# A change to a kernel

A Trainium2 kernel in Tile. Each change is traced through the code before it is run; then its result is given, and at the end why.

## The inputs

From the reference program:

~~~python
D_MODEL = 1024
BATCH = 1
SEQ = 2048
DEPTH = 1
CHUNK = 64
N_META = 16
N_MIXERS = 4
NORM_EPS = 1e-6
S5_GROUP = 16
S5_GROUPS = D_MODEL // S5_GROUP
S5_STATE = 64
S5_DT_MIN = 1e-3
S5_DT_MAX = 1e-1
RG_WIDTH = (4 * D_MODEL // 3) // 64 * 64
RG_BLOCKS = 16
RG_BLOCK = RG_WIDTH // RG_BLOCKS
RG_CONV = 4
RG_C = 8.0
SB_HEADS = 16
SB_HEAD_DIM = D_MODEL // SB_HEADS
SB_QBLOCK = 128
HG_HEADS = 8
HG_HEAD_DIM = D_MODEL // HG_HEADS
HG_BLOCK = math.gcd(CHUNK, N_META)
D_FF = (8 * D_MODEL // 3 + 127) // 128 * 128
FFN_CONV = 3
kernel_name = 'hybrid_streaming_encoder'
_first_inputs = setup_inputs
_narrow_inputs = setup_inputs
~~~

The reference program's inputs, by name, type and shape:

~~~text
x: float32 [1, 2048, 1024]
meta_tokens: float32 [16, 1024]
norm_mix: float32 [1, 1024]
norm_ffn: float32 [1, 1024]
s5_w_in: float32 [1, 1024, 1024]
s5_lam_re: float32 [1, 64, 64]
s5_lam_im: float32 [1, 64, 64]
s5_log_dt: float32 [1, 64]
s5_b_re: float32 [1, 64, 64, 16]
s5_b_im: float32 [1, 64, 64, 16]
s5_c_re: float32 [1, 64, 16, 64]
s5_c_im: float32 [1, 64, 16, 64]
s5_d: float32 [1, 1024]
s5_w_glu: float32 [1, 1024, 2048]
rg_w_in: float32 [0, 1024, 2688]
rg_conv_w: float32 [0, 4, 1344]
rg_conv_b: float32 [0, 1344]
rg_w_a: float32 [0, 16, 84, 84]
rg_b_a: float32 [0, 1344]
rg_w_i: float32 [0, 16, 84, 84]
rg_b_i: float32 [0, 1344]
rg_lambda: float32 [0, 1344]
rg_w_out: float32 [0, 1344, 1024]
sb_w_qkv: float32 [0, 1024, 3072]
sb_q_norm: float32 [0, 64]
sb_k_norm: float32 [0, 64]
sb_w_out: float32 [0, 1024, 1024]
hg_w_in: float32 [0, 1024, 4096]
hg_gamma: float32 [1, 1024]
hg_o_norm: float32 [0, 1024]
hg_w_out: float32 [0, 1024, 1024]
ffn_w_up: float32 [1, 1024, 5632]
ffn_conv_w: float32 [1, 3, 5632]
ffn_conv_b: float32 [1, 5632]
ffn_w_down: float32 [1, 2816, 1024]
~~~

## The kernel

This version passes the check below. Parts that the changes do not touch are left out, as marked.

~~~python
import itertools
import math
from contextlib import ExitStack
import concourse.bass as bass
import concourse.tile as tile
from concourse import mybir
from concourse.masks import make_identity
from concourse._compat import with_exitstack
F16 = mybir.dt.float16
F32 = mybir.dt.float32
AF = mybir.ActivationFunctionType
ALU = mybir.AluOpType
P = 128
D = 1024
DK = 8
T = 16
NCB = 8
G = 8
FF = 2816
NF = 22
EPS = 1e-6
WS = 16.0
YS = 0.25
GS = 64.0
AS = 1.0 / 16.0
def _split(v, bits):
    m, e = math.frexp(v)
    return math.ldexp(math.floor(m * 2.0 ** bits), e - bits)
TWO_PI = 2.0 * math.pi
# ... lines 30 to 32 left out
RND = 1.5 * 2.0 ** 23
PI_IN = 3.1415925
@with_exitstack
def tile_kernel(ctx: ExitStack, tc: tile.TileContext, x, meta, norm_mix, norm_ffn, w_in, lam_re, lam_im, log_dt,
                b_re, b_im, c_re, c_im, d_skip, w_glu, w_up, conv_w, conv_b, w_down, out):
    nc = tc.nc
    V, A, PE, PO, SY = nc.vector, nc.scalar, nc.tensor, nc.gpsimd, nc.sync
    x3 = x[0].rearrange("(k t) d -> t k d", t=T)
    o3 = out[0].rearrange("(k t) d -> t k d", t=T)
    const = ctx.enter_context(tc.tile_pool(name="const", bufs=1))
    dram = ctx.enter_context(tc.tile_pool(name="dram", bufs=1, space=bass.MemoryType.DRAM))
    ident = const.tile([P, P], F32, name="ident")
    make_identity(nc, ident)
    mhalf = const.tile([P, 1], F32, name="mhalf")
    V.memset(mhalf, -0.5)
    gains = const.tile([P, 16], F32, name="gains")
    cwt = const.tile([P, 4, 44], F32, name="cwt")
    yd = dram.tile([T, P, D], F32, name="yd")
    ymd = dram.tile([P, 2, NCB], F32, name="ymd")
    h1d = dram.tile([T, P, D], F32, name="h1d")
    hd = [dram.tile([8, 64, 28 * P], F16, name=f"hd{i}") for i in range(2)]
    wcd = dram.tile([231, P, 2, 512], F16, name="wcd")
    def rstd_of(pool, ss, n, nm):
        ms = pool.tile([P, 1], F32, tag="ms", bufs=4, name=f"ms{nm}")
        PO.tensor_scalar(ms[:n], ss[:n], 1.0 / D, EPS, op0=ALU.mult, op1=ALU.add)
        r = pool.tile([P, 1], F32, tag="rs", bufs=4, name=f"rs{nm}")
        PO.tensor_tensor(r[:n], ms[:n], mhalf[:n], op=ALU.pow)
        return r
    def mm3(ps, sh, sl, mh, ml, first, last):
        PE.matmul(out=ps, lhsT=sh, rhs=mh, start=first, stop=False)
        PE.matmul(out=ps, lhsT=sh, rhs=ml, start=False, stop=False)
        PE.matmul(out=ps, lhsT=sl, rhs=mh, start=False, stop=last)
    ctx.enter_context(tc.manual_schedule())
    psum = ctx.enter_context(tc.tile_pool(name="psum", bufs=2, space=bass.MemoryType.PSUM))
    cl = ctx.enter_context(ExitStack())
    big = cl.enter_context(tc.tile_pool(name="big", bufs=1))
    gl = cl.enter_context(tc.tile_pool(name="gl", bufs=1))
    wg, yT, gps, wg_eng = [], {}, {}, [PO]
    def alloc_wg():
        wg.extend(big.tile([P, DK, 2 * D], F16, tag=f"big{i}", name=f"wg{i}") for i in range(2))
    def split_wg(i, pool, tag, bufs):
        dk, hh = divmod(i, 2)
        cs_ = slice(D * hh, D * hh + D)
        st = pool.tile([P, D], F32, tag=tag, bufs=bufs, name=f"gst{dk}_{hh}")
        PO.dma_start(out=st, in_=w_glu[0, dk * P:(dk + 1) * P, cs_])
        yield
        if wg_eng[0] is V:
            V.tensor_scalar(wg[0][:, dk, cs_], st, GS, None, op0=ALU.mult)
            V.scalar_tensor_tensor(wg[1][:, dk, cs_], st, GS, wg[0][:, dk, cs_], op0=ALU.mult, op1=ALU.subtract)
        else:
            A.activation(st, st, AF.Copy, scale=GS)
            A.copy(wg[0][:, dk, cs_], st)
            PO.tensor_tensor(wg[1][:, dk, cs_], st, wg[0][:, dk, cs_], op=ALU.subtract)
    yts = {}
    def tile_of_step(n):
        return n // 2 + 8 * (n % 2)
    def load_y(t, tile_of, d0=0, d1=DK):
        yts[t] = tile_of("yt", [P, D], F32, f"yt{t}_{d0}")
        SY.dma_start(out=yts[t][:, 0:P * (d1 - d0)], in_=yd[tile_of_step(t), :, P * d0:P * d1])
    def prep_y(t, tile_of, d0=0, d1=DK, eng=A):
        w = P * (d1 - d0)
        if t not in yT:
            yT[t] = gl.tile([P, 2, DK, P], F16, tag="yT", bufs=2, name=f"yT_{t}")
        yt = yts.pop(t)
        yh = [tile_of("yh", [P, D], F16, f"yh{t}_{d0}_{i}") for i in range(2)]
        if eng is A:
            A.activation(yh[0][:, 0:w], yt[:, 0:w], AF.Copy, scale=YS)
        else:
            V.tensor_scalar(yh[0][:, 0:w], yt[:, 0:w], YS, None, op0=ALU.mult)
        V.scalar_tensor_tensor(yh[1][:, 0:w], yt[:, 0:w], YS, yh[0][:, 0:w], op0=ALU.mult, op1=ALU.subtract)
        for i in range(2):
            SY.dma_start_transpose(out=yT[t][:, i, d0:d1], in_=yh[i][:, 0:w])
    def glu_mm(t, d0=0, d1=DK):
        if t not in gps:
            tags = ("u", "u", "v", "v") if t % 2 == 0 else ("t", "t", "y", "y")
            gps[t] = [psum.tile([P, 512], F32, tag=tags[i], name=f"g{t}_{i}") for i in range(4)]
        for dk in range(d0, d1):
            for (a, b) in ((0, 0), (0, 1), (1, 0)):
                for o in range(4):
                    PE.matmul(out=gps[t][o], lhsT=yT[t][:, a, dk], rhs=wg[b][:, dk, 512 * o:512 * o + 512],
                              start=(dk == 0 and a + b == 0), stop=(dk == DK - 1 and a == 1))
    with ExitStack() as c2:
        ld = c2.enter_context(tc.tile_pool(name="ld", bufs=2, side="right"))
        s5 = c2.enter_context(tc.tile_pool(name="s5", bufs=1, side="right"))
        hnT = [big.tile([P, DK, T, P], F16, tag=f"big{i}", name=f"hnT{i}") for i in range(2)]
        hmT = [big.tile([P, DK, T], F16, name=f"hmT{i}") for i in range(2)]
        hl = s5.tile([P, 2, 2, D], F16, tag="yf", name="hl")
        junk = s5.tile([P, D], F32, tag="Toep", name="junk")
        xslots = {}
        def load_x(r, eng):
            if r == T:
                xt = s5.tile([P, D], F32, tag="tmp", name="xm")
            elif r < 3 or r >= 13:
                tag, bufs = (("S", 2), ("S", 2), ("Z", 1))[r if r < 3 else r - 13]
                xt = s5.tile([P, D], F32, tag=tag, bufs=bufs, name=f"xt{r}")
            else:
                if r % 2:
                    tag, bufs = (("Win", 1), ("CA", 2), ("CA", 2), ("U", 2), ("U", 2))[(r - 3) // 2]
                    xslots[r // 2] = s5.tile([P, 2, D], F32, tag=tag, bufs=bufs, name=f"xs{r}")
                xt = xslots[(r - 1) // 2 if r % 2 == 0 else r // 2][:, 1 - r % 2]
            n = P if r < T else T
            eng.dma_start(out=xt[:n], in_=x3[T - 1 - r] if r < T else meta)
            return xt
        def norm_a(r, xt):
            n = P if r < T else T
            ss = ld.tile([P, 1], F32, tag="ss", bufs=4, name=f"ss{r}")
            A.activation(junk[:n], xt[:n], AF.Square, accum_out=ss[:n])
            return rstd_of(ld, ss, n, f"a{r}")
        def norm_b(r, xt, rs):
            n = P if r < T else T
            hi, lo = hl[:n, r % 2, 0], hl[:n, r % 2, 1]
            A.activation(hi, xt[:n], AF.Copy, scale=rs[:n])
            V.scalar_tensor_tensor(lo, xt[:n], rs[:n], hi, op0=ALU.mult, op1=ALU.subtract)
            for t, s in zip(hnT if r < T else hmT, (hi, lo)):
                SY.dma_start_transpose(out=t[:, :, r, :] if r < T else t, in_=s)
        NG = NCB * G
        pre = s5.tile([P, NG, T + 1], F32, name="pre")
        pim = s5.tile([P, NG, T + 1], F32, name="pim")
        coef = s5.tile([P, 4, NG], F32, name="coef")
        asc = s5.tile([P, 7, 2, 32], F32, name="asc")
        sgn = s5.tile([P, 1], F32, name="sgn")
        eye = s5.tile([P, T], F32, name="eye")
        ddg = s5.tile([P, NCB, T], F32, name="ddg")
        def setup_load():
            gst = ld.tile([16, P], F32, tag="gst", bufs=1, name="gst")
            SY.dma_start(out=gst[0:8], in_=norm_mix[0].rearrange("(a p) -> a p", p=P))
            SY.dma_start(out=gst[8:16], in_=norm_ffn[0].rearrange("(a p) -> a p", p=P))
            return gst
        def setup(gst):
            tg = psum.tile([P, 512], F32, tag="t", name="tg")
            PE.transpose(out=tg[:, 0:16], in_=gst, identity=ident[:16, :16])
            V.tensor_scalar(gains[:, 0:8], tg[:, 0:8], WS, None, op0=ALU.mult)
            V.tensor_copy(gains[:, 8:16], tg[:, 8:16])
        def zero_kd():
            zero = ld.tile([P, 7 * T], F32, tag="zero", bufs=1, name="zero")
            V.memset(zero, 0.0)
            for i in range(2):
                SY.dma_start(out=kd[i].rearrange("h g x -> (h g) x")[:, 0:7 * T], in_=zero)
        def params():
            V.memset(sgn[0:64], 1.0)
            V.memset(sgn[64:128], -1.0)
            lst = ld.tile([64, 2, 2, 64], F32, tag="lst", bufs=1, name="lst")
# ... lines 175 to 177 left out
            ldt = ld.tile([64, 1], F32, tag="ldt", bufs=1, name="ldt")
            A.dma_start(out=ldt, in_=log_dt.rearrange("a g -> g a"))
            def tmp(nm):
                t = ld.tile([P, NG], F32, tag=f"q_{nm}", bufs=1, name=f"q_{nm}")
                return t
            ee, mag, n, s, hs, co, abm = (tmp(v) for v in ("ee", "mag", "n", "s", "hs", "co", "abm"))
            V.memset(ee, math.e)
            dt = ld.tile([64, 1], F32, tag="dt", bufs=1, name="dt")
# ... lines 186 to 188 left out
            zst = ld.tile([64, 2, 2, 64], F32, tag="zst", bufs=1, name="zst")
            V.tensor_scalar(zst, lst, dt, None, op0=ALU.mult)
            yield
            lam = ld.tile([P, 4, NG], F32, tag="lam", bufs=1, name="lam")
            tl = psum.tile([P, 4, NG], F32, tag="t", name="tl")
            for j, src in enumerate((lst, zst)):
                for i in range(2):
                    PE.transpose(out=tl[:, 2 * j + i], in_=src[:, i].rearrange("g c p -> g (c p)"),
                                 identity=ident[:64, :64])
            V.tensor_copy(lam, tl)
            lr, li, z, an = (lam[:, i] for i in range(4))
            dcol = ld.tile([P, NCB], F32, tag="dcol", bufs=1, name="dcol")
            SY.dma_start(out=dcol, in_=d_skip[0].rearrange("(cb c) -> c cb", c=P))
            yield
            for i in range(16):
                PO.tensor_tensor(mag[:, 4 * i:4 * i + 4], ee[:, 4 * i:4 * i + 4], z[:, 4 * i:4 * i + 4], op=ALU.pow)
                if i % 2:
                    yield
            V.tensor_reduce(eye, ident.rearrange("p (g h) -> p h g", h=T), axis=mybir.AxisListType.X, op=ALU.add)
            V.tensor_scalar(n, an, 1.0 / TWO_PI, RND, op0=ALU.mult, op1=ALU.add)
            V.tensor_tensor(ddg, dcol.unsqueeze(2).to_broadcast([P, NCB, T]),
# ... lines 210 to 246 left out
            while m < T:
# ... lines 248 to 251 left out
                w = [s5.tile([P, 2, NG, 8], F32, tag="wit", bufs=2, name=f"pw{m}_{i}") for i in range(2)]
# ... lines 253 to 261 left out
            ta = psum.tile([P, 512], F32, tag="t", name="ta")
# ... lines 263 to 268 left out
            for l in range(6):
                r0, i0 = asc[:, l, 0], asc[:, l, 1]
                t3 = ld.tile([P, 32], F32, tag="t3", bufs=1, name=f"t3_{l}")
                t4 = ld.tile([P, 32], F32, tag="t4", bufs=1, name=f"t4_{l}")
# ... lines 273 to 278 left out
        kd = [dram.tile([T, G, 23 * T], F32, name=f"kd{i}") for i in range(2)]
        ud = [dram.tile([T, P, P + 1], F32, name=f"ud{i}") for i in range(3)]
        wv = w_in[0].rearrange("(dk p) n -> p dk n", p=P)
        wt, U = {}, {}
        def load_win(cb):
            if 0 < cb < 3:
                st = s5.tile([P, DK, P], F32, tag="wit", bufs=2, name=f"wst{cb}")
            else:
                st = ld.tile([P, DK, P], F32, tag="wst", bufs=1, name=f"wst{cb}")
            SY.dma_start(out=st, in_=wv[:, :, cb * P:(cb + 1) * P])
            return st
        def split_win(cb, st):
            wp = ld.tile([P, 2, DK, 16, 8], F16, tag="win", bufs=3, name=f"win{cb}")
            ws = [wp[:, i] for i in range(2)]
            for dk in range(DK):
                src = st[:, dk].rearrange("p (g h) -> p h g", h=16)
                (V.tensor_scalar(ws[0][:, dk], src, gains[:, dk:dk + 1], None, op0=ALU.mult) if cb in (1, 2) else A.activation(ws[0][:, dk], src, AF.Copy, scale=gains[:, dk:dk + 1]))
                V.scalar_tensor_tensor(ws[1][:, dk], src, gains[:, dk:dk + 1], ws[0][:, dk], op0=ALU.mult,
                                       op1=ALU.subtract)
                yield
            wt[cb] = [t.rearrange("p dk h g -> p dk (h g)") for t in ws]
        um = {}
        ump = {}
        def emit_u_meta(cbs):
            ps = psum.tile([P, len(cbs), T], F32, tag="t", name=f"um{cbs[0]}")
            for i, cb in enumerate(cbs):
                wh, wl = wt[cb]
                for dk in range(DK):
                    mm3(ps[:, i], wh[:, dk], wl[:, dk], hmT[0][:, dk], hmT[1][:, dk], dk == 0, dk == DK - 1)
                ump[cb] = ps[:, i]
        def evict_u_meta(cb):
            um[cb] = s5.tile([P, T], F32, tag="um", bufs=3, name=f"ums{cb}")
            A.activation(um[cb], ump.pop(cb)[:, ::-1], AF.Copy, scale=1.0 / WS)
# ... lines 312 to 314 left out
        def emit_u(cb, q, part=None, w=1, tag=0, dks=range(DK)):
            wh, wl = wt[cb]
            if (cb, q) not in ups:
                ups[cb, q] = psum.tile([P, 4, P], F32, tag=utags[tag], name=f"u{cb}_{q}")
            ps = ups[cb, q]
            r = slice(0, 4) if part is None else slice(part, part + w)
            rr = slice(4 * q + r.start, 4 * q + r.stop)
            for dk in dks:
                mm3(ps[:, r], wh[:, dk], wl[:, dk], hnT[0][:, dk, rr], hnT[1][:, dk, rr], dk == 0, dk == DK - 1)
        def evict_u(cb, q):
            if cb not in um:
                if cb not in ump:
                    emit_u_meta([cb])
                evict_u_meta(cb)
            tag = "us" if cb > 2 or len(done) > 11 else ("us", "us", "sta", "stb")[len(done) % 4]
            us = s5.tile([P, 4, P + 1], F32, tag=tag, bufs=2 if tag == "us" else 1, name=f"us{cb}_{q}")
            PO.tensor_copy(us[:, :, 0:1], um[cb][:, 4 * q:4 * q + 4].unsqueeze(2))
            A.activation(us[:, :, 1:P + 1], ups.pop((cb, q)), AF.Copy, scale=1.0 / WS)
            SY.dma_start(out=ud[cb % 3][4 * q:4 * q + 4].rearrange("r c k -> c r k"), in_=us)
            done.add((cb, q))
        def load_u(cb):
            U[cb] = s5.tile([P, 2, G, P + 1], F32, tag="U", bufs=2, name=f"U{cb}")
            for f in range(2):
                SY.dma_start(out=U[cb][:, f], in_=ud[cb % 3][8 * f:8 * f + 8].rearrange(
                    "r (h g) k -> (r h) g k", g=G))
        Win, CA, Toep, Bb, Z, S, WI, CS, KS = {}, {}, {}, {}, {}, {}, {}, {}, {}
        def load_bc(cb, eng=PO):
            gs = slice(G * cb, G * cb + G)
            xs = []
            for i in range(2):
                t = s5.tile([P, G, T], F32, tag=f"X{i}", name=f"X{i}_{cb}")
                for c, b in enumerate((b_re, b_im) if i == 0 else (b_im, b_re)):
                    eng.dma_start(out=t[64 * c:64 * c + 64], in_=b[0, gs].rearrange("g p h -> p g h"))
                xs.append(t)
            ct = s5.tile([P, 3, 64], F32, tag="ct", name=f"ct{cb}")
            for i, cc in enumerate((c_re, c_im, c_re)):
                eng.dma_start(out=ct[:, i], in_=cc[0, gs].rearrange("g h p -> (g h) p"))
            return xs, ct
        def gen_b(cb, xs):
            gs = slice(G * cb, G * cb + G)
            cf = [coef[:, i, gs].unsqueeze(2).to_broadcast([P, G, T]) for i in range(4)]
            bb = s5.tile([P, G + 1, T], F32, tag="bb", bufs=2, name=f"bb{cb}")
            bs = s5.tile([P, G, T], F32, tag="bs", name=f"bs{cb}")
            t1 = s5.tile([P, G, T], F32, tag="bt1", name=f"bt1_{cb}")
            t2 = s5.tile([P, G, T], F32, tag="bt2", name=f"bt2_{cb}")
            V.memset(bb[:, G], 0.0)
            V.tensor_tensor(t1, xs[0], cf[0], op=ALU.mult)
            V.tensor_tensor(t2, xs[1], cf[1], op=ALU.mult)
            yield
            V.tensor_tensor(bb[:, 0:G], t1, t2, op=ALU.add)
            yield
            V.tensor_tensor(t1, xs[1], cf[2], op=ALU.mult)
            V.tensor_tensor(t2, xs[0], cf[3], op=ALU.mult)
            yield
            V.tensor_tensor(bs, t1, t2, op=ALU.subtract)
            yield
            Bb[cb] = bb
            WI[cb] = []
            sh = [P, G, 8, T]
            for f in range(2):
                wit = s5.tile([P, G, 8, T], F32, tag="wit", bufs=2, name=f"wit{cb}_{f}")
                tm = s5.tile([P, G, 8, T], F32, tag="tmp", name=f"wtm{cb}_{f}")
                ts_ = slice(8 * f, 8 * f + 8)
                V.tensor_tensor(wit, pre[:, gs, ts_].unsqueeze(3).to_broadcast(sh),
                                bb[:, 0:G].unsqueeze(2).to_broadcast(sh), op=ALU.mult)
                yield
                V.tensor_tensor(tm, pim[:, gs, ts_].unsqueeze(3).to_broadcast(sh),
                                bs.unsqueeze(2).to_broadcast(sh), op=ALU.mult)
                yield
                V.tensor_tensor(wit, wit, tm, op=ALU.add)
                WI[cb].append(wit)
                yield
        def transp(cb):
            win = s5.tile([P, 2, G, P], F32, tag="Win", name=f"Win{cb}")
            for f in range(2):
                for gq in range(2):
                    pt = psum.tile([P, 4, P], F32, tag="t", name=f"wt{cb}_{f}_{gq}")
                    for i in range(4):
                        PE.transpose(out=pt[:, i], in_=WI[cb][f][:, 4 * gq + i].rearrange("p a b -> p (a b)"),
                                     identity=ident)
                    A.copy(win[:, f, 4 * gq:4 * gq + 4], pt)
            Win[cb] = win
        def transp_c(cb, ct):
            pc = psum.tile([P, 2, P], F32, tag="t", name=f"pc{cb}")
            for i in range(2):
                PE.transpose(out=pc[:, i], in_=ct[:, i:i + 2].rearrange("p a b -> p (a b)"), identity=ident)
            cs = s5.tile([P, 2, G, T], F32, tag="cs", name=f"cs{cb}")
            A.activation(cs[:, 0].rearrange("p a b -> p (a b)"), pc[:, 0], AF.Copy, scale=sgn)
            A.activation(cs[:, 1].rearrange("p a b -> p (a b)"), pc[:, 1], AF.Copy, scale=-1.0)
            CS[cb] = cs
        def gen_c(cb):
            cs = CS[cb]
            ca = s5.tile([P, G, T + 1, T], F32, tag="CA", bufs=2, name=f"CA{cb}")
            sh = [P, 4, T + 1, T]
            for gh in range(2):
                g4 = slice(4 * gh, 4 * gh + 4)
                gg = slice(G * cb + 4 * gh, G * cb + 4 * gh + 4)
                tm = s5.tile([P, 4, T + 1, T], F32, tag="tmp", name=f"ctm{cb}_{gh}")
                V.tensor_tensor(ca[:, g4], pre[:, gg].unsqueeze(3).to_broadcast(sh),
                                cs[:, 0, g4].unsqueeze(2).to_broadcast(sh), op=ALU.mult)
                yield
                V.tensor_tensor(tm, pim[:, gg].unsqueeze(3).to_broadcast(sh),
                                cs[:, 1, g4].unsqueeze(2).to_broadcast(sh), op=ALU.mult)
                yield
                V.tensor_tensor(ca[:, g4], ca[:, g4], tm, op=ALU.add)
                yield
            CA[cb] = ca
        def emit_k(cb):
            ca = CA[cb]
            kp = psum.tile([P, 2, 256], F32, tag="t", name=f"kp{cb}")
# ... lines 425 to 435 left out
            ks = s5.tile([P, 2, 256], F32, tag="ks", name=f"ks{cb}")
# ... lines 437 to 441 left out
        def load_toep(cb):
            k_ = kd[cb % 2]
            tp = s5.tile([P, G, 256], F32, tag="Win" if cb == NCB - 1 else "Toep", name=f"Toep{cb}")
            for r in range(8):
                SY.dma_start(out=tp[16 * r:16 * r + 16], in_=k_[:, :, 16 * r:16 * r + 256])
            Toep[cb] = tp
        def emit_v(cb, tag="v"):
            s = s5.tile([P, 4, 2, P], F32, tag="S", bufs=2, name=f"S{cb}")
            for q2 in range(2):
                vp = psum.tile([P, 2, 2, P], F32, tag=tag, name=f"vp{cb}_{q2}")
                for q in range(2):
                    for c in range(2):
                        for f in range(2):
                            for e in range(2):
                                g = 4 * q2 + 2 * q + e
                                PE.matmul(out=vp[64 * e:64 * e + 64, q, c],
                                          lhsT=Win[cb][:, f, g, 64 * c:64 * c + 64], rhs=U[cb][:, f, g, 0:P],
                                          start=(f == 0), stop=(f == 1))
                A.copy(s[:, 2 * q2:2 * q2 + 2].rearrange("p a b c -> p (a b c)"),
                       vp.rearrange("p a b c -> p (a b c)"))
            S[cb] = s
        def cstep(cb, l, dst, src, n, nm):
# ... lines 464 to 466 left out
            ta = s5.tile([P, 4, 2, 64], F32, tag="sta", name=f"sta{nm}")
            tb = s5.tile([P, 4, 2, 64], F32, tag="stb", name=f"stb{nm}")
# ... lines 469 to 490 left out
        def emit_z(cb):
            z = s5.tile([P, G, P], F32, tag="Z", name=f"Z{cb}")
            for c in range(2):
                for e in range(2):
                    SY.dma_start(out=z.rearrange("p (q e) k -> p e q k", e=2)[64 * c:64 * c + 64, e],
                                 in_=S[cb][64 * e:64 * e + 64, :, c])
            Z[cb] = z
        def emit_y(cb, mid=None):
            u, tp, ca, z = U[cb], Toep[cb], CA[cb], Z[cb]
            mp = psum.tile([P, 2], F32, tag="y", name=f"mp{cb}")
            for b in range(2):
                for f in range(2):
                    c0 = 224 if f == 0 else 96
                    for i in range(4):
                        g = 4 * b + i
                        PE.matmul(out=mp[32 * i:32 * i + 32, b:b + 1], lhsT=tp[:, g, c0:c0 + 32],
                                  rhs=u[:, 1 - f, g, 0:1], start=(f == 0), stop=(f == 1))
            mf = s5.tile([P, 2], F32, tag="mf", name=f"mf{cb}")
            A.activation(mf, mp, AF.Gelu_apprx_tanh)
            A.dma_start(out=ymd[:, :, cb], in_=mf)
            yf = s5.tile([P, T, G, T], F32, tag="yf", name=f"yf{cb}")
            for gp in range(4):
                yp = psum.tile([P, 2, 256], F32, tag="y", name=f"yp{cb}_{gp}")
                for i in range(2):
                    g = 2 * gp + i
                    PE.matmul(out=yp[:, i], lhsT=u[:, 1, g, 1:P + 1], rhs=tp[:, g], start=True, stop=False)
                    PE.matmul(out=yp[:, i, P:256], lhsT=u[:, 0, g, 1:P + 1], rhs=tp[:, g, 0:P], start=False, stop=False)
                    PE.matmul(out=yp[:, i], lhsT=z[:, g], rhs=ca[:, g, 1:T + 1].rearrange("p a b -> p (a b)"),
                              start=False, stop=True)
                A.activation(yf[:, :, 2 * gp:2 * gp + 2].rearrange("p t g h -> p g t h"),
                             yp.rearrange("p g (t h) -> p g t h", h=T), AF.Gelu_apprx_tanh)
                if mid:
                    mid(gp)
            PO.dma_start(out=yd[0:T, :, cb * P:(cb + 1) * P].rearrange("t k c -> k t c"),
                         in_=yf.rearrange("p t g h -> p t (g h)"))
        def drive(*gens):
            gens = list(gens)
            while gens:
                for g in list(gens):
                    if next(g, 0) == 0:
                        gens.remove(g)
        cst = s5.tile([44, 4, P], F32, tag="ks", name="cst")
        def load_cst():
            for i in range(4):
                src = conv_w[0, i] if i < 3 else conv_b[0]
                SY.dma_start(out=cst[:, i], in_=src.rearrange("(a p) -> a p", p=P))
        par = params()
        seq = [0, 1, T] + list(range(2, T))
        xt, na = {}, {}
        xt[0] = load_x(0, SY)
        ws = {0: load_win(0)}
        gst = setup_load()
        next(par)
        for r in seq[1:3]:
            xt[r] = load_x(r, SY)
        ws[1] = load_win(1)
        xt[2] = load_x(2, SY)
        ws[2] = load_win(2)
        xt[3] = load_x(3, SY)
        next(par)
        na[0] = norm_a(0, xt[0])
        setup(gst)
        plan = {0: "s", 1: "s", 2: "s", 3: "su", 5: ("h04", "h14", "h24"), 7: ("h06", "h16", "h26"), 8: ("e00", "e10"),
                9: ("e20",), 11: ("m022", "m123"), 12: ("e01", "e11", "e21", "m220"), 13: ("w",),
                14: (), 15: ("m031", "k", "b", "p", "c", "e02", "e12", "e22", "e03", "l", "m132", "t", "m233",
                              "x", "e13", "e23")}
        psteps = {**{i: 1 for i in range(0, 11)}, 11: 1, 12: 2, 13: 1, 14: 1, 15: 1, 16: 1}
        for i, r in enumerate(seq):
            if i == 0:
                norm_b(r, xt.pop(r), na.pop(r))
                drive(split_win(0, ws.pop(0)))
            for r2 in seq[i + 2:i + 3] if i else seq[1:3]:
                na[r2] = norm_a(r2, xt[r2])
            if i:
                norm_b(r, xt.pop(r), na.pop(r))
            if i + 5 < len(seq):
                xt[seq[i + 5]] = load_x(seq[i + 5], A)
            if 0 < i < 3:
                drive(split_win(i, ws.pop(i)))
            if r == 5:
                bc = load_bc(0, SY)
            if r == 6:
                zero_kd()
                load_cst()
            for _ in range(psteps.get(i, 0)):
                next(par, 0)
            for e in plan.get(r, ()):
                if e == "s":
                    for cb in range(min(3, r + 1)):
                        for part in range(r + 1) if r == cb else (r,):
                            emit_u(cb, 0, part=part, tag=cb)
                elif e == "u":
                    emit_u_meta([0, 1, 2])
                elif e[0] == "h":
                    for part in (int(e[2]) % 4,):
                        emit_u(int(e[1]), 1, part=part, w=2, tag=(3, 4, 0)[int(e[1])])
                elif e == "p":
                    drive(par)
                elif e == "b":
                    drive(gen_b(0, bc[0]))
                elif e == "k":
                    transp_c(0, bc[1])
                elif e == "c":
                    drive(gen_c(0))
                elif e == "t":
                    transp(0)
                elif e == "w":
                    ws[3] = load_win(3)
                elif e == "x":
                    drive(split_win(3, ws.pop(3)))
                elif e == "l":
                    load_u(0)
                elif e[0] == "m":
                    emit_u(int(e[1]), int(e[2]), tag=int(e[3]))
                else:
                    evict_u(int(e[1]), int(e[2]))
        quads = [(cb, q) for cb in range(3, NCB) for q in range(4)]
        takes = [3, 3, 3, 3, 4, 4, 0, 0]
        wn = 4
        emit_v(0)
        tcv = psum.tile([P, 4, 44], F32, tag="t", name="tcv")
        for i in range(4):
            PE.transpose(out=tcv[:, i], in_=cst[:, i], identity=ident[:44, :44])
        V.tensor_scalar(cwt[:, 0:3], tcv[:, 0:3], 1.0 / GS, None, op0=ALU.mult)
        V.tensor_copy(cwt[:, 3], tcv[:, 3])
        bcn = load_bc(1)
        wgs = []
        NY = (5, 7)
        def s5_tile(kind, shape, dt, nm):
            if kind == "yt" and nm == "yt0_0":
                return ld.tile(shape, dt, tag="wst", bufs=1, name=nm)
            tag, bufs = ("us", 2) if kind == "yh" else ("U", 2) if nm[2] == "1" else ("S", 2)
            return s5.tile(shape, dt, tag=tag, bufs=bufs, name=nm)
        def wg_load(i):
            wgs.append(split_wg(i, *((s5, "wit", 2) if i in (6, 7, 11, 12) else (ld, "win", 3))))
            next(wgs[i])
        def wg_split(i0, i1, eng=PO):
            for i in range(i0, i1):
                wg_eng[0] = eng
                next(wgs[i], 0)
                if len(wgs) < 16:
                    wg_load(len(wgs))
        for p in range(NCB - 1):
            take = quads[:takes[p]]
            quads = quads[takes[p]:]
            pen = p + 2 == NCB
            def uq(i, dks=range(DK)):
                if i < len(take):
                    emit_u(*take[i], dks=dks)
                    if DK - 1 in dks:
                        evict_u(*take[i])
            ct = bcn[1]
            if pen:
# ... lines 644 to 646 left out
                load_y(0, s5_tile, 0, NY[0])
            fills = [gen_c(p)] * (p > 0) + [gen_b(p + 1, bcn[0])]
            if wn < NCB:
                fills.append(split_win(wn, load_win(wn)))
                wn += 1
            if p:
                emit_y(p - 1, (lambda gp: wg_split(gp, gp + (gp < 3))) if pen else None)
            if pen:
                fills.append(prep_y(0, s5_tile, 0, NY[0], V) for _ in range(1))
# ... lines 656 to 658 left out
            if pen:
                load_u(p + 1)
            drive(fills, scan(p))
            transp_c(p + 1, ct)
            uq(0)
            if not pen:
                load_u(p + 1)
            emit_k(p)
            uq(1)
# ... lines 668 to 697 left out
    hc2 = ctx.enter_context(tc.tile_pool(name="hc2", bufs=1, side="right"))
    hc = [hc2.tile([P, 28, 8, 64], F16, name=f"hc{i}") for i in range(2)]
    m2T = hc2.tile([P, DK, 4], F16, name="m2T")
    fw = ctx.enter_context(tc.tile_pool(name="fw", bufs=1, side="right"))
    NP = NH = NF // 2
# ... lines 703 to 721 left out
    NR = 9
    NA = 4
    NW = 4
    def w_load():
        if pos["load"] < len(loads):
            l = loads[pos["load"]]
            t = wst[l] = fw.tile([P, D], F32, tag="wst", bufs=NW, name=f"fst{pos['load']}")
            m, ab = divmod(l[2], 2)
            c = 2 * m + NF * ab + l[3]
            SY.dma_start(out=t.rearrange("p (dk n) -> p dk n", n=P),
                         in_=w_up[0].rearrange("(dk p) n -> p dk n", p=P)[:, :, c * P:(c + 1) * P])
            pos["load"] += 1
    def w_chain(x_, m):
        if (x_, m) not in tdone:
            tdone.add((x_, m))
            w_flush()
            s0, s1 = wst["u", x_, m, 0], wst["u", x_, m, 1]
            lo_, hi_ = slice(0, 512), slice(512, 1024)
            tm = wtmp[x_, m] = fw.tile([P, 512], F32, tag="wtmp", bufs=1, name=f"wtmp{x_}_{m}")
            PO.tensor_tensor(tm, s1[:, lo_], s0[:, lo_], op=ALU.subtract)
            PO.tensor_tensor(s1[:, lo_], s1[:, hi_], s1[:, lo_], op=ALU.subtract)
            PO.tensor_tensor(s0[:, lo_], s1[:, lo_], s0[:, lo_], op=ALU.add)
            PO.tensor_tensor(s0[:, hi_], s0[:, hi_], s0[:, lo_], op=ALU.subtract)
    def w_unit():
# ... lines 746 to 751 left out
        w = wc[units[n]] = (fw if sl_ < NA else ring[0]).tile([P, 2, 512], F16, tag=f"wc{sl_}", bufs=1, name=f"wc{n}")
# ... lines 753 to 763 left out
    def w_flush():
        while w_los:
            w, src, u = w_los.pop(0)
            V.scalar_tensor_tensor(w[:, 1], src, GS, w[:, 0], op0=ALU.mult, op1=ALU.subtract)
            SY.dma_start(out=wcd[kept[u[:1] + u[2:]]], in_=w)
            for l in [l for l in wst if users[l] == u]:
                del wst[l]
                w_load()
    def keep_down():
        lo_, hi_ = slice(0, 512), slice(512, 1024)
        st, n = {}, itertools.count()
        def load(j):
            if j < NH:
                for r in range(2):
                    st[j, r] = fw.tile([P, D], F32, tag="wst", bufs=NW, name=f"dst{j}_{r}")
                    f = j + NH * r
                    PO.dma_start(out=st[j, r], in_=w_down[0, f * P:(f + 1) * P])
        load(0)
        pend = None
        for j in range(NH):
# ... lines 784 to 786 left out
            ta, tb = (fw.tile([P, 512], F32, tag="wtmp", bufs=1, name=f"dtmp{j}_{i}") for i in range(2))
# ... lines 788 to 791 left out
            for (s, j_, i), src, sm in steps:
                if sm:
                    PO.tensor_tensor(src, sm[0], sm[1], op=sm[2])
                w = fw.tile([P, 2, 512], F16, tag=f"wc{next(n) % NA}", bufs=1, name=f"wk{s}_{j_}_{i}")
# ... lines 796 to 803 left out
    def w_units(upto):
        w_flush()
        while pos["unit"] <= upto:
            if pos["unit"] >= len(units):
                return
            w_unit()
    with ExitStack() as c3:
        gp = c3.enter_context(tc.tile_pool(name="gp", bufs=2, side="right"))
        x2 = {}
        def load_x2(t):
            if t < T:
                x2[t] = gp.tile([P, D], F32, tag="x2", name=f"x2_{t}")
                PO.dma_start(out=x2[t], in_=x3[tile_of_step(t)])
        hns = {}
        def split2(dst, src):
            A.copy(dst[:, 0], src)
            V.tensor_tensor(dst[:, 1], src, dst[:, 0], op=ALU.subtract)
        kd_ = keep_down()
        def keep(n):
            for _ in range(n):
                next(kd_, None)
        def glu_post(t):
            pt, h1 = gps.pop(t), x2.pop(t)
            j, odd = divmod(t, 2)
            sg = gp.tile([P, D], F32, tag="sg", bufs=1, name=f"sg{t}")
            ss = gp.tile([P, 1], F32, tag="ss", name=f"ss2_{t}")
# ... lines 830 to 838 left out
            hn = hns[t] = gp.tile([P, D], F32, tag="hn", name=f"hn{t}")
# ... lines 840 to 842 left out
            hl = gp.tile([P, 2, n, P], F16, tag=f"hl{odd}", bufs=1, name=f"hl{t}")
# ... lines 844 to 846 left out
            def turn(c0, c1):
                if odd and t < T - 1:
                    if c1 < 28:
                        return
                    c0 = 8
                for i in range(2):
                    SY.dma_start_transpose(out=hc[i][:, c0:c1, j, :], in_=hf[0:64, i, P * (c0 - b0):P * (c1 - b0)])
# ... lines 854 to 877 left out
        ytm, xm = (gp.tile(sh, F32, tag=nm, bufs=1, name=nm) for sh, nm in (([P, 2, DK], "ytm"), ([16, P], "xm")))
        def meta_load():
            for b in range(2):
                for tt in range(2):
                    SY.dma_start(out=ytm[64 * b:64 * b + 64, tt],
                                 in_=ymd.rearrange("(i t h) b cb -> b t i h cb", t=2, h=16)[b, tt])
            SY.dma_start(out=xm, in_=meta[14:16].rearrange("t (c p) -> (t c) p", p=P))
        def glu_meta():
            ym = gp.tile([P, DK, 2, 2], F16, tag="ym", bufs=1, name="ym")
# ... lines 887 to 889 left out
            pm = psum.tile([P, 16, 4], F32, tag="u", name="gm")
# ... lines 891 to 897 left out
            px = psum.tile([P, 16], F32, tag="v", name="pxm")
            PE.transpose(out=px, in_=xm, identity=ident[:16, :16])
            gm = gp.tile([P, 16, 4], F32, tag="gms", bufs=1, name="gms")
            A.activation(gm, pm, AF.Copy, scale=1.0 / (GS * YS))
            gs = gp.tile([P, 16, 2], F32, tag="gss", bufs=1, name="gss")
            V.tensor_tensor(gs, gm[:, :, 0:2], gm[:, :, 2:4], op=ALU.add)
            hm = gp.tile([P, DK, 2], F32, tag="hm", bufs=1, name="hm")
            sq = gp.tile([P, DK, 2], F32, tag="sq", bufs=1, name="sqm")
# ... lines 906 to 909 left out
            sm = gp.tile([P, 2], F32, tag="sm", bufs=1, name="sm")
            V.tensor_reduce(sm, sq.rearrange("p c t -> p t c"), axis=mybir.AxisListType.X, op=ALU.add)
            return hm, sm
        def glu_meta2(hm, sm):
            one = gp.tile([P, P], F32, tag="sg", bufs=1, name="one")
            V.memset(one, 1.0)
            pr = psum.tile([P, 2], F32, tag="t", name="prm")
            PE.matmul(out=pr, lhsT=one, rhs=sm, start=True, stop=True)
            rm = gp.tile([P, 2], F32, tag="rm", bufs=1, name="rm")
            V.tensor_scalar(rm, pr, 1.0 / D, EPS, op0=ALU.mult, op1=ALU.add)
            PO.tensor_tensor(rm, rm, mhalf.to_broadcast([P, 2]), op=ALU.pow)
            V.tensor_tensor(hm, hm, rm.unsqueeze(1).to_broadcast([P, DK, 2]), op=ALU.mult)
            V.tensor_tensor(hm, hm, gains[:, 8:16].unsqueeze(2).to_broadcast([P, DK, 2]), op=ALU.mult)
            A.copy(m2T[:, :, 0:2], hm)
            V.tensor_tensor(m2T[:, :, 2:4], hm, m2T[:, :, 0:2], op=ALU.subtract)
        def gp_tile(kind, shape, dt, nm):
            return gp.tile(shape, dt, tag=kind, name=nm)
        gfr = gp.tile([P, D], F32, tag="gfr", bufs=1, name="gfr")
        PO.dma_start(out=gfr, in_=norm_ffn.to_broadcast([P, D]))
# ... lines 929 to 943 left out
        for t in range(1, T):
# ... lines 945 to 956 left out
            if t == T - 1:
                cl.close()
                ring[0] = fl = ctx.enter_context(tc.tile_pool(name="fl", bufs=2))
# ... lines 960 to 969 left out
    fa = ctx.enter_context(tc.tile_pool(name="fa", bufs=1))
    fp = ctx.enter_context(tc.tile_pool(name="fp", bufs=2, side="right"))
    act = fa.tile([P, NF, T, 64], F32, name="act")
    actr = act.rearrange("p f (r a) b -> p f r (a b)", r=2)
    act16 = actr.bitcast(F16).rearrange("p f r (i n) -> p f r i n", i=2)
    halo = fa.tile([P, 44, 2], F32, name="halo")
    BLK = {1: 0, 2: 4, 6: 20, 5: 8, 7: 12, 4: 16, 3: 24}
    tagc = itertools.cycle("uvt")
    bank, hus, t8s, pms, evict = {}, {}, {}, {}, {}
    LU, LD = 6, 5
    queue, clock = {}, [0]
    def later(d, fn):
        queue.setdefault(clock[0] + d, []).append(fn)
    def tick():
        clock[0] += 1
        for fn in queue.pop(clock[0], []):
            fn()
    def halo_mm(w, k0, pm):
        w = w.rearrange("p a (dk n) -> p a dk n", n=P)
        for d in range(4):
            PE.matmul(out=pm, lhsT=w[:, 0, d], rhs=m2T[:, k0 + d], start=d == 0, stop=False)
        for d in range(4):
            PE.matmul(out=pm[:, 0:2], lhsT=w[:, 1, d], rhs=m2T[:, k0 + d, 0:2], start=False, stop=d == 3)
    def conv(kb, m, e):
# ... lines 994 to 997 left out
        y = act[:, f] if ab == 0 else fp.tile([P, T, 64], F32, tag="yb", name=f"y{kb}_{m}_{e}")
# ... lines 999 to 1003 left out
        def taps():
            V.scalar_tensor_tensor(y, hu[:, 1:17], cwt[:, 1, c:c + 1], y, op0=ALU.mult, op1=ALU.add)
            V.scalar_tensor_tensor(y, hu[:, 0:16], cwt[:, 0, c:c + 1], y, op0=ALU.mult, op1=ALU.add)
            if ab and f < NH:
                for r, dst in ((0, yr[:, 0]), (1, actr[:, f, 1])):
                    V.scalar_tensor_tensor(dst, actr[:, f, r], AS, yr[:, r], op0=ALU.mult, op1=ALU.mult)
            elif ab:
                V.scalar_tensor_tensor(y, act[:, f], AS, y, op0=ALU.mult, op1=ALU.mult)
        def hi(r):
            A.copy(act16[:, f, r, 0], yr[:, r])
        def lo(r):
            V.tensor_tensor(act16[:, f, r, 1], yr[:, r], act16[:, f, r, 0], op=ALU.subtract)
        def add11():
            for i in range(2):
                PO.tensor_tensor(yr[:, 0], yr[:, 0], act16[:, f - NH, 0, i], op=ALU.add)
# ... lines 1019 to 1030 left out
    def up(kb, m, i):
        w = wc.pop(("u", kb, m, i))
        pb = bank[m, i] = psum.tile([P, 8, 64], F32, tag=next(tagc), name=f"p{kb}_{m}_{i}")
# ... lines 1034 to 1038 left out
        if i == 1:
            for e in range(2):
                hus[m, e] = fl.tile([P, 18, 64], F32, tag=f"hu{e}", name=f"hu{kb}_{m}_{e}")
            evict[m] = [1, 2, 6, 7, 4, 5, 3]
        h0, h1 = hus[m, 0], hus[m, 1]
        if kb == 0:
            if i in (1, 5):
                pms[m, i] = psum.tile([P, 8], F32, tag="y", name=f"pm{m}_{i}")
            if i == 1:
                halo_mm(w, 0, pms[m, 1][:, 0:4])
            elif i == 2:
                halo_mm(w, 4, pms[m, 1][:, 4:8])
                ta = t8s[m] = fl.tile([P, 8], F32, tag="t8a", name=f"t8a{m}")
                A.copy(ta, pms.pop((m, 1)))
                q = fl.tile([P, 4], F32, tag="t4", bufs=1, name=f"t4a{m}")
                PO.tensor_tensor(q, ta[:, 0:4], ta[:, 4:8], op=ALU.add)
                PO.tensor_tensor(h0[:, 0:2, 0], q[:, 0:2], q[:, 2:4], op=ALU.add)
            elif i == 5:
# ... lines 1057 to 1059 left out
                tb = fl.tile([P, 8], F32, tag="t8b", bufs=1, name=f"t8b{m}")
                A.copy(tb, pms.pop((m, 5)))
                q = fl.tile([P, 4], F32, tag="t4", bufs=1, name=f"t4b{m}")
# ... lines 1063 to 1092 left out
    def mix_flush(keep=0):
        while len(mix_los) > keep:
            mix_los.pop(0)()
# ... lines 1096 to 1109 left out
    STAGES = [[((0, 0), ("12", 1), ("22", 1)), ((NH, 0), ("12", 1), ("11", -1))],
# ... lines 1111 to 1113 left out
    LAST = {"12": 0, "21": 1, "11": 2, "22": 3}
    CTAG = {"12": (fl, "hu1"), "21": (fl, "hu1"), "11": (fl, "hu0"), "22": (fp, "yb")}
    def down(kb):
        rows = slice(64 * kb, 64 * kb + 64)
        h4, o4 = (d.rearrange("(t e) k d -> e k t d", e=2) for d in (h1d, o3))
        res = {}
        def part(c, q):
            r, n = int(c[0]) - 1, int(c[1]) - 1
            return slice(4 * r + 2 * q, 4 * r + 2 * q + 2), slice(512 * n, 512 * n + 512)
        def load_res(c, q):
            tt, cs_ = part(c, q)
            pool, tag = CTAG[c]
            res[c, q] = pool.tile([P, 2, 512], F32, tag=tag, name=f"res{kb}_{c}_{q}")
            for e in range(2):
                SY.dma_start(out=res[c, q][64 * e:64 * e + 64], in_=h4[e, rows, tt, cs_])
        def store_res(c, q, t):
            tt, cs_ = part(c, q)
            for e in range(2):
                A.dma_start(out=o4[e, rows, tt, cs_][:, t], in_=res[c, q][64 * e:64 * e + 64, t])
        def mix_a(j):
            mix(ALU.add, (j, 0), (j, 0), (j + NH, 1))
        def mix_b(j):
            mix(ALU.add, (j, 1), (j, 1), (j + NH, 1))
        def mix_d(j):
            mix(ALU.subtract, (j, 1), (j, 1), (j, 0), V)
        def mix_e(j):
            mix(ALU.subtract, (j + NH, 0), (j + NH, 0), (j, 0), V if j % 2 else PO)
        plan = {}
        def put(s, j, fn, *args):
            plan.setdefault((s, j), []).append(lambda: fn(*args))
# ... lines 1144 to 1146 left out
        for j, at in enumerate((5, 5, 6, 6, 7, 8)):
# ... lines 1148 to 1158 left out
        for s, prods in enumerate(STAGES):
            n = len(prods)
            tags = ["ut", "ut", "vy", "vy"] if n == 2 else "utut"
            po = {(t4, i): psum.tile([P, 512], F32, tag=tags[t4][i], name=f"po{kb}_{s}_{t4}_{i}")
                  for t4 in range(4) for i in range(n)}
            def step(j):
                w_units(uindex["d", kb, s, j, n - 1] + LD)
                mix_flush()
                for _ in range(n):
                    tick()
                for fn in plan.get((s, j), []):
                    fn()
            def down_mm(j, t4, i):
                f0, r = prods[i][0]
                w = wc["d", kb, s, j, i]
                cs_ = slice(P * t4, P * t4 + P)
                mm3(po[t4, i], act16[:, f0 + j, r, 0, cs_], act16[:, f0 + j, r, 1, cs_], w[:, 0], w[:, 1], j == 0,
                    j == NH - 1)
# ... lines 1177 to 1203 left out
    def turn_hd(b0, b1):
        for i in range(2):
            SY.dma_start_transpose(out=hc[i][:, b0:b1].rearrange("p b j k -> p b (j k)"),
                                   in_=hd[i].rearrange("j k c -> (j k) c")[:, P * b0:P * b1])
# ... lines 1208 to 1213 left out
_INS = ['x', 'meta_tokens', 'norm_mix', 'norm_ffn', 's5_w_in', 's5_lam_re', 's5_lam_im', 's5_log_dt', 's5_b_re',
        's5_b_im', 's5_c_re', 's5_c_im', 's5_d', 's5_w_glu', 'ffn_w_up', 'ffn_conv_w', 'ffn_conv_b', 'ffn_w_down']
_OUTS = [((1, 2048, 1024), 'float32')]
def kernel(**inputs):
# ... lines 1218 to 1224 left out
    for name in _INS:
        a = _np.ascontiguousarray(inputs[name])
        arrays[f"in_{name}_dram"] = a
        args.append(nc.dram_tensor(f"in_{name}_dram", a.shape, _mybir.dt.from_np(a.dtype), kind="ExternalInput").ap())
    for i, (shape, dtype) in enumerate(_OUTS):
        dt = _mybir.dt.from_np(_np.dtype(dtype))
        args.append(nc.dram_tensor(f"out_{i}_dram", shape, dt, kind="ExternalOutput").ap())
# ... lines 1232 to 1237 left out
~~~

## The check

Each version is built for the chip and then run in the instruction-level simulator with its race detector on. The run must end, and the outputs must be finite and agree with the reference within bounds. A version can fail by a data race, a semaphore race, a deadlock, NaN or inf, wrong values, a read of memory that it has not written, or a refusal by the build. The simulator fills memory that was never written with NaN and refuses most reads of bytes that still belong to an earlier tile. Tile gives a tile its slot at its first write; tiles of one tag take their slots in the order in which the code first writes them, while other ready work may be reordered; a deadlock over slots is found when the kernel is built.

## Change 1, to the kernel above

~~~diff
--- before.py
+++ after.py
@@ -116,18 +116,17 @@
         s5 = c2.enter_context(tc.tile_pool(name="s5", bufs=1, side="right"))
         hnT = [big.tile([P, DK, T, P], F16, tag=f"big{i}", name=f"hnT{i}") for i in range(2)]
         hmT = [big.tile([P, DK, T], F16, name=f"hmT{i}") for i in range(2)]
-        hl = s5.tile([P, 2, 2, D], F16, tag="yf", name="hl")
         junk = s5.tile([P, D], F32, tag="Toep", name="junk")
         xslots = {}
         def load_x(r, eng):
             if r == T:
                 xt = s5.tile([P, D], F32, tag="tmp", name="xm")
-            elif r < 3 or r >= 13:
-                tag, bufs = (("S", 2), ("S", 2), ("Z", 1))[r if r < 3 else r - 13]
+            elif r < 3 or r == T - 1:
+                tag, bufs = (("S", 2), ("S", 2), ("Z", 1))[r % 5]
                 xt = s5.tile([P, D], F32, tag=tag, bufs=bufs, name=f"xt{r}")
             else:
                 if r % 2:
-                    tag, bufs = (("Win", 1), ("CA", 2), ("CA", 2), ("U", 2), ("U", 2))[(r - 3) // 2]
+                    tag, bufs = (("Win", 1), ("CA", 2), ("CA", 2), ("U", 2), ("U", 2), ("yf", 1))[(r - 3) // 2]
                     xslots[r // 2] = s5.tile([P, 2, D], F32, tag=tag, bufs=bufs, name=f"xs{r}")
                 xt = xslots[(r - 1) // 2 if r % 2 == 0 else r // 2][:, 1 - r % 2]
             n = P if r < T else T
@@ -140,11 +139,16 @@
             return rstd_of(ld, ss, n, f"a{r}")
         def norm_b(r, xt, rs):
             n = P if r < T else T
-            hi, lo = hl[:n, r % 2, 0], hl[:n, r % 2, 1]
-            A.activation(hi, xt[:n], AF.Copy, scale=rs[:n])
-            V.scalar_tensor_tensor(lo, xt[:n], rs[:n], hi, op0=ALU.mult, op1=ALU.subtract)
-            for t, s in zip(hnT if r < T else hmT, (hi, lo)):
-                SY.dma_start_transpose(out=t[:, :, r, :] if r < T else t, in_=s)
+            dg = ld.tile([P, P], F32, tag="dg", bufs=2, name=f"dg{r}")
+            PO.tensor_scalar(dg[:n, :n], ident[:n, :n], rs[:n], None, op0=ALU.mult)
+            for h in range(2):
+                pt = psum.tile([P, 4, P], F32, tag="t", name=f"xT{r}_{h}")
+                for i in range(4):
+                    c = P * (4 * h + i)
+                    PE.matmul(out=pt[:, i, :n], lhsT=xt[:n, c:c + P], rhs=dg[:n, :n], start=True, stop=True)
+                hi, lo = (t[:, 4 * h:4 * h + 4, r] if r < T else m[:, 4 * h:4 * h + 4] for t, m in zip(hnT, hmT))
+                A.copy(hi, pt[:, :, :n])
+                V.tensor_tensor(lo, pt[:, :, :n], hi, op=ALU.subtract)
         NG = NCB * G
         pre = s5.tile([P, NG, T + 1], F32, name="pre")
         pim = s5.tile([P, NG, T + 1], F32, name="pim")
@@ -535,77 +539,63 @@
                 src = conv_w[0, i] if i < 3 else conv_b[0]
                 SY.dma_start(out=cst[:, i], in_=src.rearrange("(a p) -> a p", p=P))
         par = params()
-        seq = [0, 1, T] + list(range(2, T))
+        seq = list(range(T)) + [T]
         xt, na = {}, {}
         xt[0] = load_x(0, SY)
         ws = {0: load_win(0)}
         gst = setup_load()
         next(par)
-        for r in seq[1:3]:
+        for r in range(1, 5):
             xt[r] = load_x(r, SY)
         ws[1] = load_win(1)
-        xt[2] = load_x(2, SY)
+        for r in range(5, T):
+            xt[r] = load_x(r, SY)
+        bc = load_bc(0, SY)
+        xt[T] = load_x(T, SY)
         ws[2] = load_win(2)
-        xt[3] = load_x(3, SY)
+        zero_kd()
+        load_cst()
         next(par)
         na[0] = norm_a(0, xt[0])
+        na[1] = norm_a(1, xt[1])
         setup(gst)
-        plan = {0: "s", 1: "s", 2: "s", 3: "su", 5: ("h04", "h14", "h24"), 7: ("h06", "h16", "h26"), 8: ("e00", "e10"),
-                9: ("e20",), 11: ("m022", "m123"), 12: ("e01", "e11", "e21", "m220"), 13: ("w",),
-                14: (), 15: ("m031", "k", "b", "p", "c", "e02", "e12", "e22", "e03", "l", "m132", "t", "m233",
-                              "x", "e13", "e23")}
-        psteps = {**{i: 1 for i in range(0, 11)}, 11: 1, 12: 2, 13: 1, 14: 1, 15: 1, 16: 1}
+        norm_b(0, xt.pop(0), na.pop(0))
+        drive(split_win(0, ws.pop(0)))
+        extra = {3: "P", 4: "P", 5: "P", 6: "P", 7: "P", 8: "PP", 9: "PP", 10: "PP", 11: "PPP", 12: "PPP", 13: "PPP", 14: "PP"}
         for i, r in enumerate(seq):
-            if i == 0:
-                norm_b(r, xt.pop(r), na.pop(r))
-                drive(split_win(0, ws.pop(0)))
-            for r2 in seq[i + 2:i + 3] if i else seq[1:3]:
+            if i + 2 < len(seq):
+                r2 = seq[i + 2]
                 na[r2] = norm_a(r2, xt[r2])
-            if i:
-                norm_b(r, xt.pop(r), na.pop(r))
-            if i + 5 < len(seq):
-                xt[seq[i + 5]] = load_x(seq[i + 5], A)
-            if 0 < i < 3:
-                drive(split_win(i, ws.pop(i)))
-            if r == 5:
-                bc = load_bc(0, SY)
-            if r == 6:
-                zero_kd()
-                load_cst()
-            for _ in range(psteps.get(i, 0)):
+            if i + 1 < len(seq):
+                r1 = seq[i + 1]
+                norm_b(r1, xt.pop(r1), na.pop(r1))
+            for _ in extra.get(i, ""):
                 next(par, 0)
-            for e in plan.get(r, ()):
-                if e == "s":
-                    for cb in range(min(3, r + 1)):
-                        for part in range(r + 1) if r == cb else (r,):
-                            emit_u(cb, 0, part=part, tag=cb)
-                elif e == "u":
-                    emit_u_meta([0, 1, 2])
-                elif e[0] == "h":
-                    for part in (int(e[2]) % 4,):
-                        emit_u(int(e[1]), 1, part=part, w=2, tag=(3, 4, 0)[int(e[1])])
-                elif e == "p":
-                    drive(par)
-                elif e == "b":
-                    drive(gen_b(0, bc[0]))
-                elif e == "k":
-                    transp_c(0, bc[1])
-                elif e == "c":
-                    drive(gen_c(0))
-                elif e == "t":
-                    transp(0)
-                elif e == "w":
-                    ws[3] = load_win(3)
-                elif e == "x":
-                    drive(split_win(3, ws.pop(3)))
-                elif e == "l":
-                    load_u(0)
-                elif e[0] == "m":
-                    emit_u(int(e[1]), int(e[2]), tag=int(e[3]))
-                else:
-                    evict_u(int(e[1]), int(e[2]))
-        quads = [(cb, q) for cb in range(3, NCB) for q in range(4)]
-        takes = [3, 3, 3, 3, 4, 4, 0, 0]
+            if i == 3:
+                drive(split_win(1, ws.pop(1)))
+            if r == T:
+                emit_u_meta([0, 1])
+                break
+            emit_u(0, r // 4, part=r % 4, tag=r // 4)
+        for q in range(4):
+            evict_u(0, q)
+        load_u(0)
+        drive(par)
+        transp_c(0, bc[1])
+        for q in range(4):
+            emit_u(1, q, tag=(4, 0, 1, 2)[q])
+            if q == 0:
+                drive(gen_b(0, bc[0]))
+            if q == 1:
+                drive(split_win(2, ws.pop(2)))
+                ws[3] = load_win(3)
+            if q == 2:
+                transp(0)
+                drive(gen_c(0))
+            evict_u(1, q)
+        drive(split_win(3, ws.pop(3)))
+        quads = [(cb, q) for cb in range(2, NCB) for q in range(4)]
+        takes = [4, 4, 4, 4, 4, 4, 0, 0]
         wn = 4
         emit_v(0)
         tcv = psum.tile([P, 4, 44], F32, tag="t", name="tcv")
~~~

### Trace

1. The hunks in order.
   - Hunk 1 drops `hl` (tag "yf"). Rows 13 and 14 become the pair `xs13` in tag "yf". Row 15 takes `[r % 5]`, which is 0, so tag "S".
   - Hunk 2 replaces the DMA transposes of `norm_b` with fp32 matmuls against a diagonal tile `dg` (new tag in `ld`, 2 x 512 bytes). It adds PSUM tiles `xT{r}_{h}` in tag "t" and writes `hnT`/`hmT` directly.
   - Hunk 3 rewrites the prologue. All loads of x go up front on SY, `seq` becomes 0..15 then T, and `plan` becomes a straight sequence. `split_win(1)` moves to i = 3 and `split_win(2)` moves to after `gen_b(0)`. `drive(par)` moves to after `load_u(0)`. `quads` starts at cb 2 and `takes` becomes six 4s.

2. Indices of `load_x`. r = 0, 1, 2 give S, S, Z. r = 3 gives Win, 5 and 7 give CA, 9 and 11 give U, and 13 gives index 5, "yf". Even r = 4 uses `xslots[(4-1)//2]` = `xslots[1]`, created by r = 3 as `r // 2` = 1. r = 14 uses `xslots[6]`, created by r = 13. `xs13` is 2 x 1024 x 4 = 8192 bytes, and `yf` is 16 x 8 x 16 x 4 = 8192. No size grows here.

3. Does `xt15` block the SY queue for ever? It is the third tile of tag "S" with two slots, so its load waits until `xt0` is released by `norm_a(0)` on A and the eight matmuls of `norm_b(0)` on PE. Those need `ident`, `rs`, a "t" bank and `xt0`. The `gst` that the earlier `setup(gst)` transposes was loaded by `gst = setup_load()`, ahead of `xt15` on SY. Nothing printed on that path needs a later SY load. Some parameter lines (175 to 177, 186 to 188) are left out, but what is printed gives no cycle here, provided each engine may advance separately.

4. Is the new matmul transpose legal and right? `lhsT=xt[:n, c:c + P]` has K = n and M = 128, and `rhs=dg[:n, :n]` gives N = n. The result is x transposed, with each column scaled by its row's rstd. A `[P, 4, P]` fp32 tile is 2048 bytes, one bank. The Trainium skill's PSUM page says that `first_mm` clears bits and not data, so the four complete groups side by side keep their values. `A.copy` and `V.tensor_tensor` read PSUM and write SBUF, and V has one PSUM input. For r = T, `pt[:, :, :16]` matches `m[:, 4h:4h+4]` of shape [128, 4, 16]. `dg` is built by PO from SBUF only. These operands hold.

5. Row order. At i = 0 the loop emits `norm_a(2)`, `norm_b(1)` and then `emit_u(0, 0, part=0)`, whose row 0 was written before the loop. At i = 7 it emits `norm_b(8)` and uses row 7. At i = 15, `norm_b(T)` precedes `emit_u(0, 3, part=3)`. At i = 16, r = T emits `emit_u_meta([0, 1])`, with `wt[1]` from i = 3 and `hmT` from i = 15. Each reader has its writer.

6. Now tag "wit", which has two slots. Its printed users are `wst1` and `wst2` (`if 0 < cb < 3:` ... `tag="wit", bufs=2`), then the params tiles `pw{m}_{i}`, then `wit0_0` and `wit0_1` of `gen_b(0)`. Before the change, all of `split_win(1)` and `split_win(2)` ran at i = 1 and 2, so both slots were free early. Now `ws[2] = load_win(2)` fills the second slot in the prologue. Its only reader is `drive(split_win(2, ws.pop(2)))` under `if q == 1`.

7. What stands between that load and that read? After the row loop come `drive(par)`, the u quads, and then at q = 0 `drive(gen_b(0, bc[0]))`. Suppose params has already finished with every `pw` slot. The slots are then: one held by `wst2`, one free. `gen_b(0)` at f = 0 does `V.tensor_tensor(wit, ...)` and takes the free slot. At f = 1 a second `wit` is written while `wit0_0` is kept in `WI[cb]`.

8. Could `wit0_0` be released first? Its last reader is `transp(0)`, under `if q == 2`, which reads `WI[cb][f]` for both f. So it is released once the f = 0 transposes on PE have read it, and these do not read `wit0_1`. Could `wst2` be released first? Its readers in `split_win(2)` are `V.tensor_scalar(ws[0][:, dk], src, ...)` (cb is in (1, 2)) and `V.scalar_tensor_tensor(ws[1][:, dk], src, ...)`, all on V. They are written at q = 1, after the f = 1 product of `gen_b(0)`, which is also on V.

9. V's first write of `wit0_1` needs a "wit" slot. The only slots are `wit0_0`'s, which waits for the f = 0 transposes of `transp(0)`, and `wst2`'s, which waits for V instructions queued behind the waiting one. If V keeps the written order, it cannot step past the waiting one, and only `wit0_0`'s slot can come free.

10. Could the scheduler lift `split_win(2)` ahead? Its inputs are ready: `wst2` is loaded, `gains` is set, and "win" has three buffers for cb 0, 1, 2. But the code enters `tc.manual_schedule()` before all of this, which points to the written order being kept.

11. The params tiles meet the same slots earlier. `w = [s5.tile(..., tag="wit", bufs=2, ...) for i in range(2)]` makes two per trip of `while m < T`, all written in code before `split_win(2)`. Only `wst1`'s slot is free for them. Lines 248 to 251 and 253 to 261 are left out, so whether the pair is live together is not visible. If it is, the stop comes there.

12. Remaining places. `load_win(3)` uses "wst", released by `split_win(0)`. `quads` from cb 2 has 24 entries and `takes` sums to 24. `evict_u(2, q)` finds no meta tile and emits its own. `dg` adds 1 KiB to `ld`; the space total cannot be formed from the printed parts. No other fault is seen.

13. Weighing. Steps 2 to 5 and 12 show sound data flow. Step 11 is, if the pair is live together, a closed slot cycle over two "wit" slots that does not depend on timing, only on V's order being as written. Since slots are settled at build, the forecast is a deadlock reported when the kernel is built, before any value is computed. The remaining doubt is a scheduler that lifts `split_win(2)`, or a refusal for space.

Verdict before the run: it deadlocks (chance of passing: 8 in 100).

### Result

The version deadlocked.

~~~text
DeadlockException: Deadlock detected!
Tile pw1_1_893 (needed by I-896, InstTensorTensor from kernel.py::260) is waiting for a slot of tag 'wit' of pool 's5' (bufs=2); all of that tag's slots are held by pw1_0_892, wst2_173.
If the tiles on a line above must be live at the same time, raise bufs= for their tag or give some of them another tag.
  line 1222, in kernel: with _tile.TileContext(nc) as tc:
~~~

## Trying a fix

Step 11 already found this stop: `pw1_0_892` and `wst2_173` hold both "wit" slots when I-896 first writes `pw1_1_893`. `wst2` must have its last reader before params reaches its pair; moving `split_win(2)` to i = 3 supplies that.

~~~diff
--- before.py
+++ after.py
@@ -574,4 +574,5 @@
             if i == 3:
                 drive(split_win(1, ws.pop(1)))
+                drive(split_win(2, ws.pop(2)))
             if r == T:
                 emit_u_meta([0, 1])
@@ -588,5 +589,4 @@
                 drive(gen_b(0, bc[0]))
             if q == 1:
-                drive(split_win(2, ws.pop(2)))
                 ws[3] = load_win(3)
             if q == 2:
~~~

Both staging tiles are now read at i = 3, while params still has all of its eight `mag` yields to run, so its pairs and later `wit0_0` and `wit0_1` get two slots. "win" already has three buffers for cb 0 to 2. The load of `wst2` follows `xt15` on SY, which needs only row 0's earlier readers. The remaining doubt is a tag inside left-out params lines, such as "tmp" held by `xm`, or the space total with `dg`. Chance of passing: 76 in 100.

The patched version passed the check.

The pass confirms that the "wit" stop is gone; the patched version was not run on a chip. The patch cures the fault and gives up only the late place of `split_win(2)`, whose V work now precedes the rest of the row loop. The cause's "must have its last reader before params" is too strong: another tag for `wst2` or a third slot would also free the pair, space permitting.

## Why change 1 failed

The deciding rule is that a tile waits until a slot of its tag is free, and that tiles of one tag are first written in the order of the code. The reader that frees a slot must therefore not stand behind the write that waits for it, neither by the kept order nor through its data. The readers of `wst2` are written after params and after the q = 0 part, and the ordering did not bring them forward. Line 260, where I-896 is made, and the lines that use the `pw` pair are left out, so that `pw1_0` is still held there rests on the message.

The unchanged prologue ran `split_win(2)` at i = 2, before the `pw` tiles, so both slots were free for the pair.

On a chip. The build stops while the instructions are being ordered, so no program exists and nothing reaches a chip.

The trace in hindsight. Steps 6 and 11 decided it: `wst2` pins one "wit" slot, and step 11 counts the one slot left for params. The late split was rightly blamed. Step 7's "Suppose params has already finished with every `pw` slot" never comes true, since the build stops ahead of `wit0_1`. Step 6's "Its printed users are" omits `wg_load`, which uses "wit" for i in (6, 7, 11, 12). The result settles step 11's doubt about the pair, and step 10's: the ordering did not lift `split_win(2)`. `gen_b(0)`'s `wit0_1` was not reached.

To carry over. When a change moves the last reader of a staged tile later, or its load earlier, list every other tile of its tag that the code first writes between the load and that reader. At each of those writes, starting with the earliest, count the tiles that are still held, the staged one and the new one included, against `bufs`.
